# A change to a kernel

A Trainium2 kernel in Tile for eight cores. Each change is traced through the code before it is run; then its result is given, and at the end why.

## The inputs

From the reference program:

~~~python
D_MODEL = 1024
BATCH = 1
SEQ = 1024
DEPTH = 1
N_MIXERS = 4
HEAD_DIM = 64
N_Q_HEADS = D_MODEL // HEAD_DIM
N_KV_HEADS = 4
GQA_GROUP = N_Q_HEADS // N_KV_HEADS
ATTN_Q_DIM = N_Q_HEADS * HEAD_DIM
ATTN_KV_DIM = N_KV_HEADS * HEAD_DIM
ATTN_IN_DIM = ATTN_Q_DIM + 2 * ATTN_KV_DIM
SWA_WINDOW = 128
SWA_BLOCK = 128
MOBA_BLOCK = 256
MOBA_TOP_K = 3
MOBA_Q_CHUNK = 64
GLA_HEADS = 4
GLA_KEY_DIM = D_MODEL // (2 * GLA_HEADS)
GLA_VAL_DIM = D_MODEL // GLA_HEADS
GLA_GATE_RANK = 16
GLA_GATE_TEMP = 16.0
GLA_IN_DIM = 2 * GLA_HEADS * GLA_KEY_DIM + 2 * GLA_HEADS * GLA_VAL_DIM + GLA_GATE_RANK
HGRN_EXPAND = 128
HGRN_HEADS = D_MODEL // HGRN_EXPAND
HGRN_KEY_DIM = HGRN_EXPAND
HGRN_VAL_DIM = D_MODEL // HGRN_HEADS
HGRN_IN_DIM = 4 * D_MODEL
LIN_CHUNK = 64
D_FF = ((8 * D_MODEL + 3 * 256 - 1) // (3 * 256)) * 256
RMS_EPS = 1e-6
kernel_name = 'hybrid_swa_moba_gla_hgrn2_trunk'
_drawn_inputs = setup_float32
def setup_float32(seed: int = 0) -> dict:
    key = jax.random.key(0)
    ks = jax.random.split(key, 20)
    n_a, n_b, n_c, n_d = [(DEPTH - kind + N_MIXERS - 1) // N_MIXERS for kind in range(N_MIXERS)]
    def normal(k, shape):
        return jax.random.normal(k, shape, jnp.float32)
    def dense(k, shape, fan_in):
        return normal(k, shape) * (fan_in ** -0.5)
    def gain(k, shape):
        return 1.0 + 0.02 * normal(k, shape)
    return {
        'x': normal(ks[0], (BATCH, SEQ, D_MODEL)),
        'norm_mix': gain(ks[1], (DEPTH, D_MODEL)),
        'norm_ffn': gain(ks[2], (DEPTH, D_MODEL)),
        'swa_w_in': dense(ks[3], (n_a, D_MODEL, ATTN_IN_DIM), D_MODEL),
        'swa_sinks': 0.5 * normal(ks[4], (n_a, N_Q_HEADS)),
        'swa_w_out': dense(ks[5], (n_a, ATTN_Q_DIM, D_MODEL), ATTN_Q_DIM),
        'moba_w_in': dense(ks[6], (n_b, D_MODEL, ATTN_IN_DIM), D_MODEL),
        'moba_w_out': dense(ks[7], (n_b, ATTN_Q_DIM, D_MODEL), ATTN_Q_DIM),
        'gla_w_in': dense(ks[8], (n_c, D_MODEL, GLA_IN_DIM), D_MODEL),
        'gla_w_decay_up': dense(ks[9], (n_c, GLA_GATE_RANK, GLA_HEADS * GLA_KEY_DIM), GLA_GATE_RANK),
        'gla_b_decay': 0.1 * normal(ks[10], (n_c, GLA_HEADS * GLA_KEY_DIM)),
        'gla_out_norm': gain(ks[11], (n_c, GLA_VAL_DIM)),
        'gla_w_out': dense(ks[12], (n_c, GLA_HEADS * GLA_VAL_DIM, D_MODEL), GLA_HEADS * GLA_VAL_DIM),
        'hgrn_w_in': dense(ks[13], (n_d, D_MODEL, HGRN_IN_DIM), D_MODEL),
        'hgrn_lb_logits': 0.5 * normal(ks[14], (DEPTH, HGRN_HEADS * HGRN_KEY_DIM)),
        'hgrn_out_norm': gain(ks[15], (n_d, HGRN_VAL_DIM)),
        'hgrn_w_out': dense(ks[16], (n_d, HGRN_HEADS * HGRN_VAL_DIM, D_MODEL), HGRN_HEADS * HGRN_VAL_DIM),
        'ffn_w_gate_up': dense(ks[17], (DEPTH, D_MODEL, 2 * D_FF), D_MODEL),
        'ffn_w_down': dense(ks[18], (DEPTH, D_FF, D_MODEL), D_FF),
        'final_norm': gain(ks[19], (D_MODEL,)),
    }
def setup_float32(seed=0):
    import zlib
    import numpy as np
    out = dict(_drawn_inputs(seed))
    spreads = {}
    factors = {'norm_mix': 5.393, 'norm_ffn': 3.905, 'final_norm': 22.731, 'swa_sinks': 33.859}
    for name, (base, spread) in spreads.items():
        noise = np.random.default_rng([zlib.crc32(name.encode()), seed]).standard_normal(out[name].shape)
        drawn = base * np.exp(spread * noise) if base else spread * noise
        out[name] = __import__('jax').numpy.asarray(drawn.astype(out[name].dtype))
    for name, factor in factors.items():
        out[name] = (out[name] * factor).astype(out[name].dtype)
    return out
def setup_inputs():
    return {k: jnp.asarray(v).astype(jnp.bfloat16) for k, v in setup_float32(0).items()}
~~~

## The kernel

This version passes the check below.

~~~python
import functools
import concourse.bass as bass
from concourse import mybir
from concourse.kernels.custom_comms.operand import DstId, remote_transfer
from concourse.libnrt import (
    TRN2_NUM_CORES_PER_NODE,
    PhysicalAddress,
    get_dma_mask_from_physical,
    logical_to_physical_core_id,
)
from concourse.masks import make_identity
NODE = TRN2_NUM_CORES_PER_NODE
BF = mybir.dt.bfloat16
F16 = mybir.dt.float16
F32 = mybir.dt.float32
ALU = mybir.AluOpType
ACTF = mybir.ActivationFunctionType
ENG = mybir.EngineType
N_CORES = 8
TOK = 128
D = 1024
KD = D // 128
N_HEADS = 16
FH = 1408
NF = FH // 128
EPS = 1e-6
BIG = 1.0e30
SLOPES = [2.0 ** (-8.0 * (h + 1) / N_HEADS) for h in range(N_HEADS)]
GROUPS = [(0, 4), (4, 7), (7, 11)]
def input_shard_spec():
    return {
        "x": (None, ("core_a", "core_b", "hbm"), None),
        "ffn_w_down": (None, "hbm", None),
    }
@functools.cache
def _phys(node_id_4):
    return [
        logical_to_physical_core_id(lg, node_id_4, trn_type="TRN2")
        for lg in range(NODE)
    ]
def _mask(src, dst):
    return get_dma_mask_from_physical(src, dst)
def _n(mask):
    return bin(mask).count("1")
class _Arm:
    def __init__(self, arm):
        self.rank = arm.logical % N_CORES
        ph = _phys(arm.node_id_4 & 1)
        base = arm.logical - self.rank
        self.ph = [ph[base + r] for r in range(N_CORES)]
    def mask(self, src, dst):
        return _mask(self.ph[src], self.ph[dst])
    def send(self, cc, sem, dst_rank, dst, src):
        pa = PhysicalAddress.from_phys(self.ph[dst_rank])
        cc.remote_dma_fused(
            [
                remote_transfer(
                    dst_ids=[DstId(rid=pa.rid, pnc=pa.pnc)],
                    dma_engine_mask=self.mask(self.rank, dst_rank),
                    remote_sem=sem.sem,
                    src=src,
                    dst=dst,
                )
            ]
        )
def kernel(tc, ins, outs):
    nc = tc.nc
    with (
        tc.sbuf_pool(name="const", bufs=1) as cp,
        tc.sbuf_pool(name="work", bufs=3) as wp,
        tc.psum_pool(name="ps", bufs=1) as ps,
    ):
        with tc.manual_schedule():
            _kernel(tc, nc, ins, outs, cp, wp, ps)
SCHEDULE = """
q0:PE P1:DVE A1:ACT qe0:ACT P2:DVE A2:ACT q1:PE tab:ACT P3:DVE P4:DVE xt0:PE qe1:DVE
K0o:PE snk:DVE ev0b:ACT ev0a:DVE K1o:PE K0p:PE K1p:PE ke0:ACT ke1:ACT Voa:PE ke2:ACT
ke3:ACT s0:PE s1:PE r0a:DVE Vob:PE r0b:DVE x0a:ACT q2:PE r1a:DVE x0b:ACT r1b:DVE
x1a:ACT s2:PE n0:DVE d0:DVE s3:PE qe2:ACT r2a:DVE Vpa:PE x1b:ACT r2b:DVE T0:PE x2a:ACT
n1:DVE Vpb:PE d1:DVE e0:ACT r3a:DVE s4:PE T1:PE x2b:ACT r3b:DVE q3:PE r4a:DVE e1:ACT
ve:DVE x4a:ACT s5:PE n2:DVE r4b:DVE qe3:ACT p0:PE d2:POOL x3a:ACT r5a:DVE s6:PE
x3b:ACT o0:DVE r5b:DVE p1:PE x5a:ACT r6a:DVE w0:PE x4b:ACT n3:DVE d3:DVE T2:PE r6b:DVE
o1:ACT s7:PE e2:ACT T3:PE n4:DVE d4:DVE w1:PE x5b:ACT r7a:DVE p2:PE r7b:DVE e3:ACT
T4:PE o2:DVE x6a:ACT n5:DVE d5:DVE p3:PE x6b:ACT e4:DVE w2:PE o3:ACT T5:PE n6:DVE
x7a:ACT d6:DVE p4:PE w3:PE e5:ACT o4:DVE x7b:ACT T6:PE p5:PE e6:ACT w4:PE n7:DVE
d7:DVE o5:ACT T7:PE p6:PE e7:ACT tab2:ACT w5:PE o6:DVE p7:PE w6:PE o7:DVE w7:PE
"""
def _kernel(tc, nc, ins, outs, cp, wp, ps):
    sync_dep = mybir.DependencyInfo(
        mybir.DependencyClass.Sync, mybir.DependencyReason.DATA
    )
    def bank(tag, shape, dt=F32):
        bufs = 2 if tag in ("s", "pT") else 1
        return ps.tile(shape, dt, tag=tag, name=tag, bufs=bufs)
    xp_sb = cp.tile([128, D], BF, name="xp_sb")
    h2p = cp.tile([128, KD, TOK], BF, name="h2p")
    prt_o = cp.tile([128, D], BF, name="prt_o")
    prt_e = cp.tile([128, D], BF, name="prt_e")
    fin = [cp.tile([128, D], BF, name=f"fin{r}") for r in range(1, N_CORES)]
    fin_rs = cp.tile([128, N_CORES], F32, name="fin_rs")
    x_sb = cp.tile([128, D], BF, name="x_sb")
    nw = cp.tile([16, 128], BF, name="nw")
    sink_b = cp.tile([128, N_HEADS], BF, name="sink_b")
    wf = cp.tile([128, D], BF, name="wf")
    win = ins["swa_w_in"][0].rearrange("(k p) c -> p k c", p=128)
    wk = cp.tile([128, KD, 256], BF, name="wk")
    wv = cp.tile([128, KD, 256], BF, name="wv")
    wq = [cp.tile([128, KD, 256], BF, name=f"wq{i}", tag=f"wq{i}") for i in range(4)]
    issued = []
    def load(out, in_, window=4, eng=None):
        d = (eng or nc.sync).dma_start(out=out, in_=in_)
        if len(issued) >= window and eng is None:
            tc.add_manual_dep(
                d.ins, issued[-window].ins.name, sync_dep, reason="window"
            )
        issued.append(d)
        return d
    load(x_sb[:], ins["x"][0])
    def load_in(t, c, js=(0, 1), window=4):
        for j in js:
            k4 = slice(4 * j, 4 * j + 4)
            load(t[:, k4], win[:, k4, c : c + 256], window)
    load_in(wq[0], 0, (0,))
    nc.sync.dma_start(
        out=nw[0:8, :], in_=ins["norm_mix"][0].rearrange("(k p) -> k p", p=128)
    )
    nc.sync.dma_start(
        out=nw[8:16, :], in_=ins["norm_ffn"][0].rearrange("(k p) -> k p", p=128)
    )
    load_in(wq[0], 0, (1,))
    load_in(wq[1], 256, window=3)
    load_in(wk, 1024)
    nc.sync.dma_start(
        out=sink_b[:], in_=ins["swa_sinks"][0].partition_broadcast(128)
    )
    load_in(wv, 1280)
    load_in(wq[2], 512)
    load_in(wq[3], 768)
    pid = nc.sync.partition_id()
    half = nc.sync.snap((pid % 2) * FH)
    wov = ins["swa_w_out"][0].rearrange("(q j p) c -> p q j c", p=64, j=4)
    wo = [cp.tile([128, 4, D], BF, name=f"wo{P}") for P in range(2)]
    for P in range(2):
        for e in range(2):
            load(wo[P][64 * e : 64 * e + 64], wov[:, 2 * P + e])
    gu = ins["ffn_w_gate_up"][0].rearrange("(k p) c -> p k c", p=128)
    wg, wu = [], []
    for gi, (a, b) in enumerate(GROUPS):
        n = (b - a) * 128
        tg = [cp.tile([128, 4, n], BF, name=f"wg{gi}_{j}") for j in range(2)]
        tu = [cp.tile([128, 4, n], BF, name=f"wu{gi}_{j}") for j in range(2)]
        for tl, base in ((tg, 0), (tu, 2 * FH)):
            for j in range(2):
                load(
                    tl[j][:],
                    gu[:, 4 * j : 4 * j + 4, bass.ds(half + base + a * 128, n)],
                    window=3,
                )
        wg.append(tg)
        wu.append(tu)
    dist = cp.tile([128, 256], F32, name="dist")
    nc.gpsimd.iota(
        dist[:],
        pattern=[[-1, 256]],
        base=128,
        channel_multiplier=1,
        allow_small_or_imprecise_dtypes=True,
    )
    junk = cp.tile([128, D], BF, name="junk")
    wrm = cp.tile([128, 512], BF, name="wrm")
    eps_c = cp.tile([128, 1], F32, name="eps_c")
    nc.vector.memset(eps_c[:], EPS)
    warm = cp.tile([128, 1], F32, name="warm")
    ones = cp.tile([128, 128], BF, name="ones")
    def table(func):
        nc.scalar.activation(warm[:], eps_c[:], func)
    def sqrt(out, sumsq, bias=None):
        nc.scalar.activation(
            out, sumsq, ACTF.Sqrt, scale=1.0 / D, bias=eps_c[:] if bias is None else bias
        )
    def rsqrt(out, sumsq, bias=None):
        sqrt(out, sumsq, bias)
        nc.vector.reciprocal(out, out)
    kT = cp.tile([128, 4, 256], F16, name="kT", tag="t2k2")
    table(ACTF.Sqrt)
    warm_ps = bank("o", [128, 512])
    def warm_pe(n):
        for _ in range(n):
            nc.tensor.matmul(
                warm_ps[:], wrm[:, 0:128], wrm[:], start=True, stop=True
            )
    ident = cp.tile([128, 128], BF, name="ident")
    ident_h = cp.tile([128, 128], F16, name="ident_h")
    own = dist[:, 128:256]
    nc.vector.tensor_scalar(ident[:], own, 0.0, None, ALU.is_equal)
    nc.vector.tensor_scalar(ident_h[:], own, 0.0, None, ALU.is_equal)
    nc.vector.memset(wrm[:], 0.0)
    warm_pe(4)
    for lo, pattern, mult, op in (
        (128, [[-1, 128]], 1, ALU.is_ge),
        (0, [[1, 128]], -1, ALU.is_gt),
    ):
        nc.gpsimd.affine_select(
            out=dist[:, lo : lo + 128],
            in_=dist[:, lo : lo + 128],
            pattern=pattern,
            compare_op=op,
            fill=BIG,
            base=0,
            channel_multiplier=mult,
        )
    for g in range(4):
        c = 64 * (1 - g % 2)
        nc.gpsimd.memset(kT[c : c + 64, g], 0.0)
    bias = cp.tile([128, N_HEADS, 257], F32, name="bias")
    def build_bias(h):
        if h % 2:
            nc.scalar.mul(bias[:, h, 0:256], dist[:], SLOPES[h])
        else:
            nc.vector.tensor_scalar(
                bias[:, h, 0:256], dist[:], SLOPES[h], None, ALU.mult
            )
    for h in range(11):
        build_bias(h)
    nsink = cp.tile([128, N_HEADS], F32, name="nsink")
    with tc.collective(
        replica_groups=[list(range(N_CORES))],
        shared_outs=[xp_sb[:], h2p[:], prt_o[:], prt_e[:]] + [f[:] for f in fin] + [fin_rs[:]],
        sems=7 + N_CORES - 1,
    ) as cc:
        s_h2 = cc.sems[0]
        s_x = cc.sems[1]
        s_o = cc.sems[2:4]
        s_e = cc.sems[4:7]
        s_fin = cc.sems[7:]
        def switch(engine):
            for arm in tc.SwitchCoreId([engine], n=4 * NODE):
                yield _Arm(arm)
        for a in switch(ENG.Pool):
            prv, nxt = (a.rank - 1) % N_CORES, (a.rank + 1) % N_CORES
            a.send(cc, s_x, nxt, xp_sb[:], x_sb[:])
            cc.wait_inc(s_x, _n(a.mask(prv, a.rank)), acquire=[xp_sb[:]])
        x1_ps = [None, None]
        def residual():
            for j in range(2):
                x1_ps[j] = bank("xb" if j else "xa", [128, 4, TOK])
                for m in range(4):
                    c = (4 * j + m) * 128
                    nc.tensor.matmul(
                        x1_ps[j][:, m],
                        x_sb[:, c : c + 128],
                        ident[:],
                        start=(m == 0),
                        stop=False,
                        skip_group_check=True,
                    )
        nwT_ps = bank("q", [128, 16], BF)
        nwT = cp.tile([128, 16], F32, name="nwT")
        ss = cp.tile([128, 3], F32, name="ss")
        rstd = cp.tile([128, 2], F32, name="rstd")
        xn = [cp.tile([128, D], F16, name=f"xn{b}", tag=f"t2k{b}") for b in range(2)]
        junk2 = cp.tile([128, 512], BF, name="junk2")
        def sumsq_act(src, c):
            nc.scalar.activation(
                junk[:, 0:512], src[:, 0:512], ACTF.Square, accum_out=ss[:, c : c + 1]
            )
        def sumsq_dve(src):
            nc.vector.tensor_tensor_reduce(
                out=junk2[:],
                in0=src[:, 512:1024],
                in1=src[:, 512:1024],
                scale=1.0,
                scalar=0.0,
                op0=ALU.mult,
                op1=ALU.add,
                accum_out=ss[:, 2:3],
            )
        def sumsq_add(c):
            nc.vector.tensor_tensor(
                ss[:, c : c + 1], ss[:, c : c + 1], ss[:, 2:3], ALU.add
            )
        sumsq_act(x_sb, 1)
        sumsq_dve(x_sb)
        sumsq_add(1)
        rsqrt(rstd[:, 1:2], ss[:, 1:2])
        nc.vector.tensor_scalar(xn[1][:], x_sb[:], rstd[:, 1:2], None, ALU.mult)
        for h in range(11, N_HEADS):
            build_bias(h)
        for a in switch(ENG.Pool):
            if a.rank == 0:
                nc.gpsimd.memset(bias[:, :, 0:128], BIG)
        for t in (prt_o, prt_e):
            nc.gpsimd.memset(t[:], 0.0)
        hT = cp.tile([128, KD, 256], F16, name="hT")
        def xtrans(b):
            t_ps = [
                bank(tag, [128, n, TOK], F16)
                for tag, n in zip(("s", "s") if b else ("s", "o"), (5, 3))
            ]
            for k in range(KD):
                nc.tensor.transpose(
                    t_ps[k // 5][:, k % 5],
                    xn[b][:, k * 128 : k * 128 + 128],
                    ident_h[:],
                )
            return t_ps
        def evac(b, t_ps, j):
            bs = slice(128 * b, 128 * b + 128)
            if j == 0:
                nc.vector.tensor_tensor(
                    hT[:, 0:5, bs],
                    t_ps[0][:],
                    nwT[:, 0:5].unsqueeze(2).to_broadcast([128, 5, TOK]),
                    ALU.mult,
                )
            else:
                for k in range(5, 8):
                    nc.scalar.mul(hT[:, k, bs], t_ps[1][:, k - 5], nwT[:, k : k + 1])
        residual()
        warm_pe(1)
        nc.tensor.transpose(nwT_ps[:], nw[:], ident[0:16, 0:16])
        nc.vector.tensor_copy(nwT[:], nwT_ps[:])
        warm_pe(1)
        to = xtrans(1)
        warm_pe(1)
        evac(1, to, 0)
        evac(1, to, 1)
        v = cp.tile([128, 2, 256], F16, name="v")
        qT = cp.tile([128, 8, TOK], F16, name="qT")
        k_ps = [None, None]
        v_ps = []
        def kproj(P, b):
            if k_ps[P] is None:
                k_ps[P] = bank("pT", [128, 256])
            bs = slice(128 * b, 128 * b + 128)
            for k in range(KD):
                nc.tensor.matmul(
                    k_ps[P][:, bs],
                    wk[:, k, P * 128 : P * 128 + 128],
                    hT[:, k, bs],
                    start=(k == 0),
                    stop=(k == KD - 1),
                )
        def kevac(g, copy):
            P, e = divmod(g, 2)
            r = slice(64 * e, 64 * e + 64)
            copy(kT[r, g], k_ps[P][r, :])
        def vproj(b, ks):
            if not v_ps:
                v_ps.append(bank("o", [128, 2, 256]))
            for k in ks:
                nc.tensor.matmul(
                    v_ps[0][:, b],
                    hT[:, k, 128 * b : 128 * b + 128],
                    wv[:, k],
                    start=(k == 0),
                    stop=(k == KD - 1),
                )
        def vevac(copy):
            copy(v[:], v_ps[0][:])
        st_q = {}
        def qproj(i):
            q_ps = bank("q", [128, 2, TOK])
            for c in range(2):
                P, j = divmod(2 * i + c, 4)
                for k in range(KD):
                    for e in range(2):
                        nc.tensor.matmul(
                            q_ps[64 * e : 64 * e + 64, c],
                            wq[2 * P + e][:, k, 64 * j : 64 * j + 64],
                            hT[:, k, 128:256],
                            start=(k == 0),
                            stop=(k == KD - 1),
                        )
            st_q[i] = q_ps
        def qevac(i, eng):
            o, q_ps = qT[:, 2 * i : 2 * i + 2], st_q.pop(i)
            if eng == "ACT":
                nc.scalar.mul(o, q_ps[:], -0.125)
            else:
                nc.vector.tensor_scalar(o, q_ps[:], -0.125, None, ALU.mult)
        ngm = cp.tile([128, N_HEADS], F32, name="ngm")
        den = cp.tile([128, N_HEADS], F32, name="den")
        oT = cp.tile([128, KD, TOK], F16, name="oT")
        st_s, st_p, st_r, st_d, st_tp, st_t, st_o = {}, {}, {}, {}, {}, {}, {}
        def scores(t):
            s_ps = bank("s", [128, 2, 256])
            for e in range(2):
                nc.tensor.matmul(
                    s_ps[:, e], qT[:, t], kT[:, 2 * (t // 4) + e], start=True, stop=True
                )
            st_s[t] = s_ps
        def head(t, e):
            P, j = divmod(t, 4)
            return 8 * P + 4 * e + j
        def rowmax(t, e):
            h = head(t, e)
            nc.vector.tensor_tensor_reduce(
                out=bias[:, h, 0:256],
                in0=st_s[t][:, e],
                in1=bias[:, h, 0:256],
                scale=1.0,
                scalar=nsink[:, h : h + 1],
                op0=ALU.add,
                op1=ALU.min,
                accum_out=ngm[:, h : h + 1],
            )
        def exps(t, e):
            h, c = head(t, e), 2 * t + e
            if e == 0:
                st_p[t] = wp.tile([128, 2, 257], F16, name="p_sb", bufs=4)
            nc.scalar.activation(
                st_p[t][:, e],
                bias[:, h],
                ACTF.Exp,
                bias=ngm[:, h : h + 1],
                scale=-1.0,
                accum_out=den[:, c : c + 1],
            )
        def recip(t):
            st_r[t] = wp.tile([128, 2], F32, name="rd")
            nc.vector.reciprocal(st_r[t][:], den[:, 2 * t : 2 * t + 2])
        def diag(t, eng):
            dg = wp.tile([128, 2, 128], F16, name="dg")
            for e in range(2):
                (nc.gpsimd if eng == "POOL" else nc.vector).tensor_scalar(
                    dg[:, e], ident_h[:], st_r[t][:, e : e + 1], None, ALU.mult
                )
            st_d[t] = dg
        def transp(t):
            pT_ps = bank("pT", [128, 2, 2, TOK])
            for e in range(2):
                for b in range(2):
                    nc.tensor.matmul(
                        pT_ps[:, e, b],
                        st_p[t][:, e, 128 * b : 128 * b + 128],
                        st_d[t][:, e],
                        start=True,
                        stop=True,
                    )
            st_tp[t] = pT_ps
        def tevac(t, copy):
            pT_ps = st_tp.pop(t)
            pT = wp.tile([128, 2, 2, TOK], F16, name="pT")
            copy(pT[:], pT_ps[:])
            st_t[t] = pT
        def pv(t):
            if t % 4 == 0:
                st_o[0] = bank("o", [128, 4, TOK])
            o_ps = st_o[0][:, t % 4]
            for b in range(2):
                for e in range(2):
                    g = 2 * (t // 4) + e
                    nc.tensor.matmul(
                        o_ps[64 * e : 64 * e + 64, :],
                        v[:, b, g * 64 : g * 64 + 64],
                        st_t[t][:, e, b],
                        start=(b == 0),
                        stop=(b == 1),
                    )
        def oevac(t, copy):
            copy(oT[:, t], st_o[0][:, t % 4])
        def outp(t):
            for m in range(KD):
                nc.tensor.matmul(
                    x1_ps[m // 4][:, m % 4],
                    wo[t // 4][:, t % 4, m * 128 : m * 128 + 128],
                    oT[:, t],
                    start=False,
                    stop=(t == 7),
                    skip_group_check=True,
                )
        copies = {"ACT": nc.scalar.copy, "DVE": nc.vector.tensor_copy}
        xt = {}
        def run(task, eng):
            op, arg = task[0], task[1:]
            if task == "xt0":
                xt[0] = xtrans(0)
            elif task in ("ev0a", "ev0b"):
                evac(0, xt[0], int(task == "ev0b"))
            elif task == "P1":
                sumsq_dve(xp_sb)
            elif task == "A1":
                sumsq_act(xp_sb, 0)
            elif task == "P2":
                sumsq_add(0)
            elif task == "A2":
                sqrt(rstd[:, 0:1], ss[:, 0:1])
            elif task == "P3":
                nc.vector.reciprocal(rstd[:, 0:1], rstd[:, 0:1])
            elif task == "P4":
                nc.vector.tensor_scalar(
                    xn[0][:], xp_sb[:], rstd[:, 0:1], None, ALU.mult
                )
            elif task == "snk":
                nc.vector.tensor_scalar(
                    bias[:, :, 256], sink_b[:], -1.0, None, ALU.mult
                )
                nc.vector.tensor_scalar(nsink[:], sink_b[:], -1.0, None, ALU.mult)
            elif task == "tab":
                table(ACTF.Exp)
            elif task == "tab2":
                table(ACTF.Sqrt)
            elif op == "K":
                kproj(int(arg[0]), int(arg[1] == "o"))
            elif op == "V":
                ks = range(4) if arg[1] == "a" else range(4, 8)
                vproj(int(arg[0] == "o"), ks)
            elif task == "ve":
                vevac(copies[eng])
            elif task[:2] == "qe":
                qevac(int(task[2]), eng)
            elif task[:2] == "ke":
                kevac(int(task[2]), copies[eng])
            elif op == "r":
                rowmax(int(arg[0]), int(arg[1] == "b"))
            elif op == "x":
                exps(int(arg[0]), int(arg[1] == "b"))
            elif op == "d":
                diag(int(arg), eng)
            elif op == "e":
                tevac(int(arg), copies[eng])
            elif op == "o":
                oevac(int(arg), copies[eng])
            else:
                {"q": qproj, "s": scores, "n": recip, "T": transp, "p": pv, "w": outp}[
                    op
                ](int(arg))
        todo = SCHEDULE.split()
        first_rows = todo.index("r0a:DVE")
        for item in todo[:first_rows]:
            run(*item.split(":"))
        odd = nc.vector.snap(nc.vector.partition_id() % 2)
        slot = {
            n: (nc.vector.snap(odd * n), nc.vector.snap(n - odd * n)) for n in (4, 3)
        }
        odd8, even8 = nc.vector.snap(odd * KD), nc.vector.snap(KD - odd * KD)
        nc.vector.memset(ones[:], 1.0)
        for item in todo[first_rows:]:
            run(*item.split(":"))
        h2o = cp.tile([128, KD, TOK], BF, name="h2o", tag="t2k0")
        h2 = cp.tile([128, KD, TOK], BF, name="h2", tag="t2k1")
        x1b = cp.tile([128, KD, TOK], BF, name="x1b")
        sq = cp.tile([128, KD, TOK], BF, name="sq")
        for m in (4, 6):
            nc.vector.tensor_tensor(
                h2o[:, m : m + 2],
                x1_ps[1][:, m - 4 : m - 2],
                nwT[:, 8 + m : 10 + m].unsqueeze(2).to_broadcast([128, 2, TOK]),
                ALU.mult,
            )
        for m in range(4):
            nc.scalar.mul(h2o[:, m], x1_ps[0][:, m], nwT[:, 8 + m : 9 + m])
        for j in range(2):
            nc.scalar.activation(sq[:, 4 * j : 4 * j + 4], x1_ps[j][:], ACTF.Square)
        def proj(hT, w, tag, n, k_outer=False):
            acc = bank(tag, [128, n, TOK])
            order = (
                [(f, k) for k in (0, 4, 5, 1, 6, 7, 2, 3) for f in range(n)]
                if k_outer
                else [(f, k) for f in range(n) for k in range(KD)]
            )
            for f, k in order:
                nc.tensor.matmul(
                    acc[:, f],
                    w[k // 4][:, k % 4, f * 128 : f * 128 + 128],
                    hT[:, k],
                    start=(k == 0 and (f == 0 or not k_outer)),
                    stop=(k == KD - 1),
                    skip_group_check=True,
                )
            return acc
        acts = [
            cp.tile([128, 2 * (b - a), TOK], BF, name=f"act{gi}")
            for gi, (a, b) in enumerate(GROUPS)
        ]
        def put_act(gi, partner, sg, u):
            n = GROUPS[gi][1] - GROUPS[gi][0]
            nc.vector.tensor_tensor(
                acts[gi][:, bass.ds(slot[n][partner], n)], sg[:], u, ALU.mult
            )
        rstd2 = cp.tile([128, TOK], F32, name="rstd2")
        for gi in range(2):
            n = GROUPS[gi][1] - GROUPS[gi][0]
            g_ps = proj(h2o, wg[gi], "s", n, k_outer=(gi == 0))
            if gi == 0:
                ss_ps = bank("q", [128, TOK])
                for m in range(KD):
                    nc.tensor.matmul(
                        ss_ps[:], ones[:], sq[:, m], start=(m == 0), stop=(m == KD - 1)
                    )
                rsqrt(rstd2[:], ss_ps[:])
                table(ACTF.Silu)
                for m in range(KD):
                    scaled_rows = nc.vector.scalar_tensor_tensor(
                        h2[:, m],
                        x1_ps[m // 4][:, m % 4],
                        nwT[:, 8 + m : 9 + m],
                        rstd2[:],
                        ALU.mult,
                        ALU.mult,
                    )
                for a in switch(ENG.Pool):
                    a.send(cc, s_h2, a.rank ^ 1, h2p[:], h2[:])
                    cc.wait_inc(s_h2, _n(a.mask(a.rank ^ 1, a.rank)), acquire=[h2p[:]])
                wdv = ins["ffn_w_down"][0].rearrange("(k p) c -> p k c", p=128)
                wd = []
                for f in range(0, NF, 2):
                    nf = min(2, NF - f)
                    t = cp.tile([128, nf, D], BF, name=f"wd{f}")
                    d = load(t[:], wdv[:, f : f + nf, :], window=3)
                    if f == 0:
                        tc.add_manual_dep(d.ins, scaled_rows.ins.name, sync_dep, reason="h2")
                    wd.append(t)
                load(wf[:], ins["final_norm"][:].partition_broadcast(128), window=3)
                for j in range(2):
                    nc.scalar.copy(x1b[:, 4 * j : 4 * j + 4], x1_ps[j][:])
            u_ps = proj(h2o, wu[gi], "pT", n)
            sg = wp.tile([128, n, TOK], BF, name="sg")
            gs = wp.tile([128, n, TOK], F32, name="gs", bufs=2)
            ur = wp.tile([128, n, TOK], BF, name="ur")
            rb = rstd2[:].unsqueeze(1).to_broadcast([128, n, TOK])
            nc.vector.tensor_tensor(gs[:], g_ps[:], rb, ALU.mult)
            nc.scalar.activation(sg[:], gs[:], ACTF.Silu)
            nc.vector.tensor_tensor(ur[:], u_ps[:], rb, ALU.mult)
            put_act(gi, 0, sg, ur[:])
        x1n = cp.tile([128, D], BF, name="x1n", tag="t2k2")
        for j in range(2):
            n_ps = bank("xb" if j else "xa", [128, 512])
            for m in range(4):
                nc.tensor.matmul(
                    n_ps[:, m * 128 : m * 128 + 128],
                    x1b[:, 4 * j + m],
                    ident[:],
                    start=True,
                    stop=True,
                )
            nc.scalar.copy(x1n[:, 512 * j : 512 * j + 512], n_ps[:])
        h2s = cp.tile([128, 2 * KD, TOK], BF, name="h2s", tag="wq2")
        for src, first in ((h2, odd8), (h2p, even8)):
            nc.vector.tensor_copy(h2s[:, bass.ds(first, KD)], src[:])
        def scaled(gi, rows, put):
            n = GROUPS[gi][1] - GROUPS[gi][0]
            g_ps = proj(rows, wg[gi], "s", n)
            u_ps = proj(rows, wu[gi], "pT", n)
            sg = wp.tile([128, n, TOK], BF, name="sg")
            nc.scalar.activation(sg[:], g_ps[:], ACTF.Silu)
            put(sg, u_ps)
        def put_last(parity):
            def put(sg, u_ps):
                nc.vector.tensor_tensor(
                    acts[2][:, 4 * parity : 4 * parity + 4], sg[:], u_ps[:], ALU.mult
                )
            return put
        for gi in range(2):
            scaled(gi, h2p, lambda sg, u_ps: put_act(gi, 1, sg, u_ps[:]))
        scaled(2, h2s[:, KD : 2 * KD], put_last(1))
        chunks = [(0, 512), (512, 896), (896, 1024)]
        def down(acc, parity, c0, c1):
            for f in range(NF):
                gi = next(i for i, g in enumerate(GROUPS) if f < g[1])
                a, b = GROUPS[gi]
                nc.tensor.matmul(
                    acc[:],
                    acts[gi][:, parity * (b - a) + f - a],
                    wd[f // 2][:, f % 2, c0:c1],
                    start=(f == 0),
                    stop=(f == NF - 1),
                    skip_group_check=True,
                )
        def exchange(owner, sems, dst, src, cols):
            for a in switch(ENG.Pool):
                for sem, (c0, c1) in zip(sems, cols):
                    if a.rank % 2 != owner:
                        a.send(cc, sem, a.rank ^ 1, dst[:, c0:c1], src[:, c0:c1])
                    else:
                        cc.wait_inc(
                            sem, _n(a.mask(a.rank ^ 1, a.rank)), acquire=[dst[:, c0:c1]]
                        )
        x2 = cp.tile([128, D], F32, name="x2", tag="wq0")
        pout_t = cp.tile([128, 2, D], BF, name="pout", tag="wq1")
        pout = [pout_t[:, p] for p in range(2)]
        y_o = cp.tile([128, D], BF, name="y_o")
        ssf = cp.tile([128, 6], F32, name="ssf")
        rs = cp.tile([128, 2], F32, name="rs")
        halves = [slice(0, 512), slice(512, 1024)]
        d_o = [bank("o" if j else "q", [128, 512]) for j in range(2)]
        for j, cs in enumerate(halves):
            down(d_o[j], 1, 512 * j, 512 * j + 512)
            nc.scalar.copy(pout[1][:, cs], d_o[j][:])
            nc.vector.tensor_tensor(x2[:, cs], d_o[j][:], x1n[:, cs], ALU.add)
        exchange(1, s_o, prt_o, pout[1], [(0, 512), (512, 1024)])
        for j, cs in enumerate(halves):
            nc.vector.tensor_tensor(x2[:, cs], x2[:, cs], prt_o[:, cs], ALU.add)
            nc.vector.tensor_tensor_reduce(
                out=junk[:, cs],
                in0=x2[:, cs],
                in1=x2[:, cs],
                scale=1.0,
                scalar=0.0,
                op0=ALU.mult,
                op1=ALU.add,
                accum_out=ssf[:, j : j + 1],
            )
        nc.vector.tensor_scalar(
            ssf[:, 0:1], ssf[:, 0:1], 1.0 / D, EPS, ALU.mult, ALU.add
        )
        scaled(2, h2s[:, 0:KD], put_last(0))
        table(ACTF.Sqrt)
        rsqrt(rs[:, 1:2], ssf[:, 1:2], bias=ssf[:, 0:1])
        for cs in halves:
            nc.vector.scalar_tensor_tensor(
                y_o[:, cs], x2[:, cs], rs[:, 1:2], wf[:, cs], ALU.mult, ALU.mult
            )
        d_e = [
            bank(tag, [128, c1 - c0]) for tag, (c0, c1) in zip(("xa", "xb", "s"), chunks)
        ]
        x2e_t = cp.tile([128, D], F32, name="x2e", tag="wq3")
        x2e = x2e_t[:, 0:512]
        for i, (c0, c1) in enumerate(chunks):
            down(d_e[i], 0, c0, c1)
            nc.scalar.copy(pout[0][:, c0:c1], d_e[i][:])
            if i == 0:
                nc.vector.tensor_tensor(
                    x2e[:], d_e[0][:], x1n[:, 0:512], ALU.add
                )
        for a in switch(ENG.Pool):
            if a.rank % 2:
                fin_r = fin[a.rank - 1][:]
                a.send(cc, s_fin[a.rank - 1], 0, fin_r, y_o[:])
                for sem, (c0, c1) in zip(s_e, chunks):
                    a.send(cc, sem, a.rank ^ 1, prt_e[:, c0:c1], pout[0][:, c0:c1])
            else:
                for sem, (c0, c1) in zip(s_e, chunks):
                    cc.wait_inc(
                        sem, _n(a.mask(a.rank ^ 1, a.rank)), acquire=[prt_e[:, c0:c1]]
                    )
                if a.rank == 0:
                    for r in (1, 3, 5, 7):
                        cc.wait_inc(
                            s_fin[r - 1], _n(a.mask(r, 0)), acquire=[fin[r - 1][:]]
                        )
        def square(i, src):
            c0, c1 = chunks[i]
            nc.scalar.activation(
                junk[:, c0:c1], src, ACTF.Square, accum_out=ssf[:, 2 + i : 3 + i]
            )
            if i < 2:
                nc.vector.tensor_scalar(
                    ssf[:, 2 + i : 3 + i],
                    ssf[:, 2 + i : 3 + i],
                    1.0 / D,
                    ssf[:, 1 + i : 2 + i] if i else EPS,
                    ALU.mult,
                    ALU.add,
                )
        xw = cp.tile([128, D], BF, name="xw")
        lo = slice(*chunks[0])
        nc.vector.tensor_tensor(x2e[:], x2e[:], prt_e[:, lo], ALU.add)
        nc.vector.tensor_tensor(xw[:, lo], x2e[:], wf[:, lo], ALU.mult)
        square(0, x2e[:])
        for i in (1, 2):
            cs = slice(*chunks[i])
            for src in (x1n, prt_e):
                nc.tensor.matmul(
                    d_e[i][:],
                    ident[:],
                    src[:, cs],
                    start=False,
                    stop=True,
                    skip_group_check=True,
                )
            square(i, d_e[i][:])
            nc.vector.tensor_tensor(xw[:, cs], d_e[i][:], wf[:, cs], ALU.mult)
        rsqrt(rs[:, 0:1], ssf[:, 4:5], bias=ssf[:, 3:4])
        late = (2, 4, 6)
        for a in switch(ENG.Pool):
            if a.rank in late:
                r, sem = a.rank, s_fin[a.rank - 1]
                for c in (lo, slice(512, 1024)):
                    a.send(cc, sem, 0, fin[r - 1][:, c], xw[:, c])
                a.send(cc, sem, 0, fin_rs[:, r : r + 1], rs[:, 0:1])
            elif a.rank == 0:
                for r in late:
                    cc.wait_inc(
                        s_fin[r - 1],
                        3 * _n(a.mask(r, 0)),
                        acquire=[fin[r - 1][:], fin_rs[:, r : r + 1]],
                    )
        for a in switch(ENG.DVE):
            if a.rank == 0:
                for r in (0,) + late:
                    t, scale = (fin[r - 1], fin_rs[:, r : r + 1]) if r else (xw, rs[:, 0:1])
                    nc.vector.tensor_scalar(t[:], t[:], scale, None, ALU.mult)
        ov = outs[0][0].rearrange("(r p) f -> r p f", p=TOK)
        for a in switch(ENG.SP):
            if a.rank == 0:
                for r in (1, 3, 5, 7, 0) + late:
                    nc.sync.dma_start(out=ov[r], in_=fin[r - 1][:] if r else xw[:])
~~~

## The check

Each version is built for the chip and then run in the instruction-level simulator with its race detector on. The run must end, and the outputs must be finite and agree with the reference within bounds. A version can fail by a data race, a semaphore race, a deadlock, NaN or inf, wrong values, a read of memory that it has not written, or a refusal by the build. The simulator fills memory that was never written with NaN and refuses most reads of bytes that still belong to an earlier tile. Tile gives a tile its slot at its first write; tiles of one tag take their slots in the order in which the code first writes them, while other ready work may be reordered; a deadlock over slots is found when the kernel is built. The race detector takes semaphore waits and drains, with what follows from them, as order. Queue order serves between TensorE's matmuls and transposes, except in the row-tile case below; on another engine it does not order a compute instruction's write after an earlier compute instruction's read, whatever the distance. It also counts as data races, when nothing orders them, two engines on one PSUM bank and 32-partition quadrant, reads included; two matmuls from different row tiles of one tiling mode into one bank and quadrant; and two Pool instructions in which different Q7 cores both read or both write the same 16 partitions, the cores being counted from each operand's start partition. A wait on an engine's compute instruction covers its earlier compute instructions. Most reads of SBUF or PSUM bytes last written under another tensor's name are refused, padding included.

## Change 1, to the kernel above

~~~diff
--- before.py
+++ after.py
@@ -96,8 +96,7 @@
     h2p = cp.tile([128, KD, TOK], BF, name="h2p")
     prt_o = cp.tile([128, D], BF, name="prt_o")
     prt_e = cp.tile([128, D], BF, name="prt_e")
-    fin = [cp.tile([128, D], BF, name=f"fin{r}") for r in range(1, N_CORES)]
-    fin_rs = cp.tile([128, N_CORES], F32, name="fin_rs")
+    fin = [cp.tile([128, D + 2], BF, name=f"fin{r}") for r in range(1, N_CORES)]
     x_sb = cp.tile([128, D], BF, name="x_sb")
     nw = cp.tile([16, 128], BF, name="nw")
     sink_b = cp.tile([128, N_HEADS], BF, name="sink_b")
@@ -172,6 +171,7 @@
     nc.vector.memset(eps_c[:], EPS)
     warm = cp.tile([128, 1], F32, name="warm")
     ones = cp.tile([128, 128], BF, name="ones")
+    nc.vector.memset(ones[:], 1.0)
     def table(func):
         nc.scalar.activation(warm[:], eps_c[:], func)
     def sqrt(out, sumsq, bias=None):
@@ -225,7 +225,7 @@
     nsink = cp.tile([128, N_HEADS], F32, name="nsink")
     with tc.collective(
         replica_groups=[list(range(N_CORES))],
-        shared_outs=[xp_sb[:], h2p[:], prt_o[:], prt_e[:]] + [f[:] for f in fin] + [fin_rs[:]],
+        shared_outs=[xp_sb[:], h2p[:], prt_o[:], prt_e[:]] + [f[:] for f in fin],
         sems=7 + N_CORES - 1,
     ) as cc:
         s_h2 = cc.sems[0]
@@ -237,9 +237,12 @@
             for arm in tc.SwitchCoreId([engine], n=4 * NODE):
                 yield _Arm(arm)
         for a in switch(ENG.Pool):
-            prv, nxt = (a.rank - 1) % N_CORES, (a.rank + 1) % N_CORES
-            a.send(cc, s_x, nxt, xp_sb[:], x_sb[:])
-            cc.wait_inc(s_x, _n(a.mask(prv, a.rank)), acquire=[xp_sb[:]])
+            if a.rank < N_CORES - 1:
+                a.send(cc, s_x, a.rank + 1, xp_sb[:], x_sb[:])
+            if a.rank:
+                cc.wait_inc(s_x, _n(a.mask(a.rank - 1, a.rank)), acquire=[xp_sb[:]])
+            else:
+                nc.gpsimd.memset(xp_sb[:], 0.0)
         x1_ps = [None, None]
         def residual():
             for j in range(2):
@@ -526,17 +529,7 @@
                 {"q": qproj, "s": scores, "n": recip, "T": transp, "p": pv, "w": outp}[
                     op
                 ](int(arg))
-        todo = SCHEDULE.split()
-        first_rows = todo.index("r0a:DVE")
-        for item in todo[:first_rows]:
-            run(*item.split(":"))
-        odd = nc.vector.snap(nc.vector.partition_id() % 2)
-        slot = {
-            n: (nc.vector.snap(odd * n), nc.vector.snap(n - odd * n)) for n in (4, 3)
-        }
-        odd8, even8 = nc.vector.snap(odd * KD), nc.vector.snap(KD - odd * KD)
-        nc.vector.memset(ones[:], 1.0)
-        for item in todo[first_rows:]:
+        for item in SCHEDULE.split():
             run(*item.split(":"))
         h2o = cp.tile([128, KD, TOK], BF, name="h2o", tag="t2k0")
         h2 = cp.tile([128, KD, TOK], BF, name="h2", tag="t2k1")
@@ -623,6 +616,12 @@
             nc.vector.tensor_tensor(gs[:], g_ps[:], rb, ALU.mult)
             nc.scalar.activation(sg[:], gs[:], ACTF.Silu)
             nc.vector.tensor_tensor(ur[:], u_ps[:], rb, ALU.mult)
+            if gi == 0:
+                odd = nc.vector.snap(nc.vector.partition_id() % 2)
+                slot = {
+                    n: (nc.vector.snap(odd * n), nc.vector.snap(n - odd * n)) for n in (4, 3)
+                }
+                odd8, even8 = nc.vector.snap(odd * KD), nc.vector.snap(KD - odd * KD)
             put_act(gi, 0, sg, ur[:])
         x1n = cp.tile([128, D], BF, name="x1n", tag="t2k2")
         for j in range(2):
@@ -715,18 +714,17 @@
         d_e = [
             bank(tag, [128, c1 - c0]) for tag, (c0, c1) in zip(("xa", "xb", "s"), chunks)
         ]
-        x2e_t = cp.tile([128, D], F32, name="x2e", tag="wq3")
-        x2e = x2e_t[:, 0:512]
+        x2e = cp.tile([128, D], F32, name="x2e", tag="wq3")
         for i, (c0, c1) in enumerate(chunks):
             down(d_e[i], 0, c0, c1)
             nc.scalar.copy(pout[0][:, c0:c1], d_e[i][:])
-            if i == 0:
+            if i < 2:
                 nc.vector.tensor_tensor(
-                    x2e[:], d_e[0][:], x1n[:, 0:512], ALU.add
+                    x2e[:, c0:c1], d_e[i][:], x1n[:, c0:c1], ALU.add
                 )
         for a in switch(ENG.Pool):
             if a.rank % 2:
-                fin_r = fin[a.rank - 1][:]
+                fin_r = fin[a.rank - 1][:, 0:D]
                 a.send(cc, s_fin[a.rank - 1], 0, fin_r, y_o[:])
                 for sem, (c0, c1) in zip(s_e, chunks):
                     a.send(cc, sem, a.rank ^ 1, prt_e[:, c0:c1], pout[0][:, c0:c1])
@@ -738,62 +736,64 @@
                 if a.rank == 0:
                     for r in (1, 3, 5, 7):
                         cc.wait_inc(
-                            s_fin[r - 1], _n(a.mask(r, 0)), acquire=[fin[r - 1][:]]
+                            s_fin[r - 1], _n(a.mask(r, 0)), acquire=[fin[r - 1][:, 0:D]]
                         )
         def square(i, src):
             c0, c1 = chunks[i]
             nc.scalar.activation(
                 junk[:, c0:c1], src, ACTF.Square, accum_out=ssf[:, 2 + i : 3 + i]
             )
-            if i < 2:
-                nc.vector.tensor_scalar(
-                    ssf[:, 2 + i : 3 + i],
-                    ssf[:, 2 + i : 3 + i],
-                    1.0 / D,
-                    ssf[:, 1 + i : 2 + i] if i else EPS,
-                    ALU.mult,
-                    ALU.add,
-                )
-        xw = cp.tile([128, D], BF, name="xw")
-        lo = slice(*chunks[0])
-        nc.vector.tensor_tensor(x2e[:], x2e[:], prt_e[:, lo], ALU.add)
-        nc.vector.tensor_tensor(xw[:, lo], x2e[:], wf[:, lo], ALU.mult)
-        square(0, x2e[:])
-        for i in (1, 2):
-            cs = slice(*chunks[i])
-            for src in (x1n, prt_e):
-                nc.tensor.matmul(
-                    d_e[i][:],
-                    ident[:],
-                    src[:, cs],
-                    start=False,
-                    stop=True,
-                    skip_group_check=True,
-                )
-            square(i, d_e[i][:])
-            nc.vector.tensor_tensor(xw[:, cs], d_e[i][:], wf[:, cs], ALU.mult)
-        rsqrt(rs[:, 0:1], ssf[:, 4:5], bias=ssf[:, 3:4])
+        def fold(i):
+            nc.vector.tensor_scalar(
+                ssf[:, 2 + i : 3 + i],
+                ssf[:, 2 + i : 3 + i],
+                1.0 / D,
+                ssf[:, 1 + i : 2 + i] if i else EPS,
+                ALU.mult,
+                ALU.add,
+            )
+        xw = cp.tile([128, D + 2], BF, name="xw")
+        xw_rs = xw[:, D : D + 2].bitcast(F32)
+        lo, mid, hi = (slice(*c) for c in chunks)
+        for i, cs in enumerate((lo, mid)):
+            nc.vector.tensor_tensor(x2e[:, cs], x2e[:, cs], prt_e[:, cs], ALU.add)
+            square(i, x2e[:, cs])
+            if i == 0:
+                nc.vector.tensor_tensor(xw[:, lo], x2e[:, lo], wf[:, lo], ALU.mult)
+            fold(i)
+        nc.vector.tensor_tensor(xw[:, mid], x2e[:, mid], wf[:, mid], ALU.mult)
+        for src in (x1n, prt_e):
+            nc.tensor.matmul(
+                d_e[2][:],
+                ident[:],
+                src[:, hi],
+                start=False,
+                stop=True,
+                skip_group_check=True,
+            )
+        square(2, d_e[2][:])
+        rsqrt(xw_rs, ssf[:, 4:5], bias=ssf[:, 3:4])
+        nc.vector.tensor_tensor(xw[:, hi], d_e[2][:], wf[:, hi], ALU.mult)
         late = (2, 4, 6)
         for a in switch(ENG.Pool):
             if a.rank in late:
                 r, sem = a.rank, s_fin[a.rank - 1]
-                for c in (lo, slice(512, 1024)):
-                    a.send(cc, sem, 0, fin[r - 1][:, c], xw[:, c])
-                a.send(cc, sem, 0, fin_rs[:, r : r + 1], rs[:, 0:1])
+                for c in (lo, slice(512, D + 2)):
+                    a.send(cc, sem, 0, fin[r - 1][:, c].bitcast(F32), xw[:, c].bitcast(F32))
             elif a.rank == 0:
                 for r in late:
                     cc.wait_inc(
-                        s_fin[r - 1],
-                        3 * _n(a.mask(r, 0)),
-                        acquire=[fin[r - 1][:], fin_rs[:, r : r + 1]],
+                        s_fin[r - 1], 2 * _n(a.mask(r, 0)), acquire=[fin[r - 1][:]]
                     )
         for a in switch(ENG.DVE):
             if a.rank == 0:
                 for r in (0,) + late:
-                    t, scale = (fin[r - 1], fin_rs[:, r : r + 1]) if r else (xw, rs[:, 0:1])
-                    nc.vector.tensor_scalar(t[:], t[:], scale, None, ALU.mult)
+                    t = fin[r - 1] if r else xw
+                    nc.vector.tensor_scalar(
+                        t[:, 0:D], t[:, 0:D], t[:, D : D + 2].bitcast(F32), None, ALU.mult
+                    )
         ov = outs[0][0].rearrange("(r p) f -> r p f", p=TOK)
         for a in switch(ENG.SP):
             if a.rank == 0:
                 for r in (1, 3, 5, 7, 0) + late:
-                    nc.sync.dma_start(out=ov[r], in_=fin[r - 1][:] if r else xw[:])
+                    nc.sync.dma_start(out=ov[r], in_=(fin[r - 1] if r else xw)[:, 0:D])
~~~

### Trace

1. The hunks, in order.
 - `fin` tiles widen from `[128, D]` to `[128, D + 2]` BF; `fin_rs` is removed.
 - `ones` gets its memset at its creation instead of mid-schedule.
 - `shared_outs` drops `fin_rs`; the semaphore count stays 14.
 - The `s_x` ring becomes a line: rank 7 does not send, rank 0 does not wait and memsets `xp_sb`.
 - The schedule runs in one loop; `odd`, `slot`, `odd8`, `even8` move into `gi == 0`, before `put_act`.
 - `x2e` becomes a full `[128, D]` F32 tile on tag `wq3`; chunks 0 and 1 are both added into it on DVE.
 - Odd ranks send into, and rank 0 acquires, `fin[..][:, 0:D]`.
 - `square` is split into `square` and `fold`; chunk 1 leaves the TensorE accumulation; `xw` is `[128, D + 2]` with the scale in its last two columns.
 - Late sends are two, in F32 view; the wait is `2 * _n`; scale and store use `[:, 0:D]`.

2. Space. Each `fin` row goes from 2048 to 2052 bytes, padded to 2080: 7 × 32 = 224 more. `xw` adds 32 and `fin_rs` removes 32. The net is +224.
 - Const tiles: activations, `fin`, small inputs and `wf` to 27136; `wk`, `wv`, `wq` and `wo` to 68096; gate/up weights 45056, giving 113152; `dist` through `ident_h` to 120128; `bias` 16448; the rest through `hT`, `oT`, `sq`, `acts` and `rstd2` to 161472; `wd` 22528; `y_o`, `ssf`, `rs` and `xw` to 188192.
 - Work tiles: 4224 + 96 + 1536 + 3072 + 3072 + 4096 + 3072 = 19168.
 - Total 207360 bytes. The Trainium skill's SBUF page gives about 208 KiB usable. It fits, with about 5,500 bytes over.

3. The line on `s_x`. Rank 0 sends to 1 and takes the `else` branch. Rank 3 sends to 4 and waits for `_n(mask(2, 3))`, which rank 2 supplies. Rank 7 waits on rank 6 and sends nothing. Every wait has exactly one sender with the same mask, and the one removed send (7 to 0) is paired with the one removed wait. Nothing increments `s_x` on rank 0 and nothing there waits on it. No cycle is possible: no arm's send depends on its own wait.

4. Rank 0's `nc.gpsimd.memset(xp_sb[:], 0.0)`. Can a remote write race it? `a.rank + 1` is never 0, so none targets rank 0's `xp_sb`. Its readers are P1, P4 on DVE and A1 on ACT. `xp_sb` is a tracked tile, so Tile gives those readers a wait on the Pool write in the arm; the kernel's `bias` memset for rank 0 reaches the DVE `rowmax` through the same kind of arm. Pool then goes on to `bias`, `prt_o`, `prt_e`, different bytes.

5. Does a zero row block produce NaN? `ss` becomes 0, `sqrt` gives sqrt(EPS) = 1e-3, the reciprocal 1000, and `xn[0]` = 0 × 1000 = 0. So `kT` and `v` for block 0 are zero. `bias[:, :, 0:128]` is BIG on rank 0, so `rowmax` takes its minimum elsewhere, and `exps` computes exp(ngm − 1e30) = 0. Finite, and the masked keys contribute nothing, as the reference needs for the first tokens.

6. `ones` is written on DVE before any read; its only reader is `ss_ps` in `gi == 0`. It is a dedicated tile with nothing earlier in its slot. Closes.

7. Snaps. The first use of `slot` is `put_act(0, 0, ...)`, directly after the new block; `gi == 1` and the later `put_act(gi, 1, ...)` come after. `odd8` and `even8` are first used for `h2s`. All uses are on DVE, where the values are snapped. The definitions precede every use and the values are unchanged.

8. `x2e`. The slot: `wq[3]` is `KD * 256 * 2` = 4096 bytes, and `x2e` is 1024 × 4 = 4096. The last reader of `wq[3]` is a `qproj`, long before. Writes cover 0:896; reads are `lo` (0:512) and `mid` (512:896) only. Columns 896:1024 are never read, so no unwritten byte is touched.

9. PSUM in the down loop. For i = 1, ACT copies `d_e[1]` (tag `xb`) and DVE now also reads it. The Trainium skill's PSUM page says two engines reading one bank and quadrant collide. Is the pair ordered? Both access one PSUM tile, and Tile serialises any same-bank pair of two engines within a tensor; this includes two reads. For i = 2 DVE does not read in the loop. Later only `d_e[2]` gets matmuls with `start=False`: its bank was cleared at f = 0 and its 128 columns' bits set by `down`; nothing else issues into that bank in between, so `x1n` and `prt_e` add onto the sum. `d_e[2]` is then read by ACT in `square(2, ...)` and by DVE for `hi`, again one tile; besides, the DVE reciprocal in `rsqrt` waits for the ACT sqrt, which needs `ssf[:, 4:5]` from that square.

10. The arithmetic. `square(0)` writes `ssf[2]`, `fold(0)` makes it s0/D + EPS. `square(1)` writes `ssf[3]`, `fold(1)` makes it s1/D + `ssf[2]`. `square(2)` writes `ssf[4]`; `sqrt` takes `ssf[4]`/D + `ssf[3]`. That is the full mean plus EPS once. Chunk 1 is `d_e[1] + x1n + prt_e` in fp32 on DVE, the sum the matmuls used to form. On odd ranks `prt_e` is zero from the Pool memset, so the unused result stays finite.

11. The view `xw[:, D : D + 2].bitcast(F32)`. The byte offset is 2048, a multiple of 4, and the row is 1026 BF = 513 fp32, so the view is whole words on each partition: `[128, 1]`. ACT writes it, DVE inverts it in place. As a `tensor_scalar` scalar it is a legal fp32 `[P, 1]` operand. All operands start at partition 0.

12. Late sends. `lo` is 512 BF = 256 words; `slice(512, 1026)` is 514 BF = 257 words. Together they cover 0:1026, and before them `xw` is written at `lo`, `mid`, `hi` and the scale. Would the scale's low half read as a bf16 NaN? Both sides are viewed as F32, so it travels as one fp32. A data pair seen as fp32 takes its exponent from the upper finite bf16, so it is not NaN either. Increments per late rank: 2 × `_n(mask(r, 0))`, and the wait is `2 * _n(...)`; only both complete sends meet it. The third send and its share of the count are removed together.

13. Rank 0's reads. `fin[0]`, `fin[2]`, `fin[4]`, `fin[6]` (odd ranks) are written at 0:D and stored at `[:, 0:D]`; their last two columns are unwritten and unread. `fin[1]`, `fin[3]`, `fin[5]` are fully written before the acquire of `[:]`. For r = 0, `xw` supplies its own scale. The DVE scaling writes 0:D and reads D:D+2, disjoint from its output; the SP stores depend on it through the tiles.

14. Does a bitcast change the tensor name or hide a dependency? The views are taken from the same tiles, and no printed line renames them; the tracking inside the builder is not printed, so nothing failing can be rested on it.

15. Weighing. Counts, ranges, bank sharing and space all close. The riskiest new access is the F32-view send of `xw[:, 512:1026]` into `fin`, read back in BF with an fp32 scale; the 1026-element row and the `2 * _n(a.mask(r, 0))` wait with `acquire=[fin[r - 1][:]]` close it. The forecast is that the version passes.

Verdict before the run: it passes the check (chance of passing: 86 in 100).

### Result

The version passed the check.

## Why change 1 passed

A near version produced NaN or inf:

~~~text
concourse.bass_interp.WorkerFailure: Worker process crashed during simulation: 5 (exit code 1)
Worker 5 raised bass_rust.NonfiniteError: xw_6427 has 1 nan elements, 0.0015199416342412452%
~~~

From that version to this one:

~~~diff
--- before.py
+++ after.py
@@ -780,5 +780,5 @@
                 r, sem = a.rank, s_fin[a.rank - 1]
                 for c in (lo, slice(512, D + 2)):
-                    a.send(cc, sem, 0, fin[r - 1][:, c], xw[:, c])
+                    a.send(cc, sem, 0, fin[r - 1][:, c].bitcast(F32), xw[:, c].bitcast(F32))
             elif a.rank == 0:
                 for r in late:
~~~

The place most easily broken is the send of the late ranks' second piece, `slice(512, D + 2)`. It carries 512 bf16 values and one fp32 scale, `xw_rs = xw[:, D : D + 2].bitcast(F32)`. Viewed as bf16, the scale is two elements, and its low half is arbitrary mantissa bits. Where eight of those bits fill a bf16 exponent with ones and the fraction is not zero, that half reads as NaN although the scale is finite.

The near version sent `xw[:, c]` undecorated. Its message names `xw_6427` with 1 NaN at 0.0015199416342412452%, which is 1 in 65792 = 128 × 514. That is exactly `xw[:, 512:1026]` as bf16. The message does not name the column, and no printed line shows which rank worker 5 is. The passing version moves the same bytes and its outputs are finite, so the NaN was no data value; that leaves the low half of one partition's scale.

The passing lines put `.bitcast(F32)` on both sides. The scale is then one fp32 word, and each data pair takes its exponent from its upper, finite bf16. The widths 512 and 514 are even and start on word boundaries. The deciding rule, that the simulator tests a send's source by the dtype of its view, follows from the message's count together with the one line that differs. The bytes moved are the same, so no harm on a chip is shown; a chip was not run.

The trace in hindsight. The forecast was right. Step 12 decided it: it asked whether the scale's low half would "read as a bf16 NaN" and closed that with the F32 views, which the near version lacked. One sentence of step 3 is false: "Nothing increments `s_x` on rank 0 and nothing there waits on it." Code after the join of the arms waits for the largest count that any arm announced, so rank 0's readers of `xp_sb` do wait on `s_x`; the join pads the arm that announced less, which is why that wait is met. The other steps hold. The space sum in step 2 recounts to 207360 bytes, under the about 208 KiB usable, and the two sends match `2 * _n(a.mask(r, 0))`. Step 14 rested on the builder's dependency tracking, which is not printed; the pass settles that doubt for the checker, along with the two engines on `d_e[1]` in step 9.

To carry over. When a change packs an fp32 value into a bf16 tile, check the dtype under which every later read or remote send views those bytes: a half of a finite fp32 can be a bf16 NaN to the simulator.
